# A change to a kernel

A Trainium2 kernel in raw Bass. Each change is traced through the code before it is run; then its result is given, and at the end why.

## The inputs

From the reference program:

~~~python
D_MODEL = 1024
BATCH = 1
SEQ = 512
DEPTH = 1
DEC_BATCH = 8
DEC_SEQ = 1
PAST_LEN = 2048
PAGE_SIZE = 128
N_HEADS = 16
HEAD_DIM = 64
N_KV_HEADS = 4
GROUP = N_HEADS // N_KV_HEADS
WINDOW = 128
BLOCK = 128
ROPE_THETA = 500000.0
ROPE_DIM = HEAD_DIM // 4
Q_WIDTH = N_HEADS * HEAD_DIM
KV_WIDTH = N_KV_HEADS * HEAD_DIM
POOL_WINDOWS = (2, 4, 8, 16)
POOL_GROUPS = 4
POOL_WIDTH = D_MODEL // 2
POOL_GROUP_DIM = POOL_WIDTH // POOL_GROUPS
POOL_STATE = max(POOL_WINDOWS) - 1
N_MEM = 256
MEM_HEADS = 4
MEM_HEAD_DIM = 64
MEM_WIDTH = MEM_HEADS * MEM_HEAD_DIM
N_BRANCHES = 3
IN_SIZES = (Q_WIDTH, KV_WIDTH, KV_WIDTH, POOL_WIDTH, MEM_WIDTH, N_BRANCHES * D_MODEL)
IN_WIDTH = sum(IN_SIZES)
N_EXPERT_GROUPS = 4
EXPERTS_PER_GROUP = 4
N_EXPERTS = N_EXPERT_GROUPS * EXPERTS_PER_GROUP
TOP_K_INNER = 2
D_EXPERT = 512
ALPHA = (2.0 * DEPTH) ** 0.25
BETA = (8.0 * DEPTH) ** -0.25
LN_EPS = 1e-5
kernel_name = 'hybrid_swa_pool_memxattn_hmoe_step'
~~~

The reference program's inputs, by name, type and shape:

~~~text
x_prompt: float32 [1, 512, 1024]
x_sample: float32 [8, 1, 1024]
cache_win_k: float32 [1, 8, 128, 4, 64]
cache_win_v: float32 [1, 8, 128, 4, 64]
state_pool: float32 [1, 8, 15, 512]
cache_mem_k: float32 [1, 8, 256, 4, 64]
cache_mem_v: float32 [1, 8, 256, 4, 64]
mem_prompt: float32 [1, 256, 1024]
w_in: float32 [1, 1024, 5376]
sinks: float32 [1, 16]
w_pool_mix: float32 [1, 4, 128, 128]
pool_scale: float32 [1, 512]
w_mem_k: float32 [1, 1024, 256]
w_mem_v: float32 [1, 1024, 256]
w_branch_a: float32 [1, 1024, 1024]
w_branch_b: float32 [1, 512, 1024]
w_branch_c: float32 [1, 256, 1024]
w_out: float32 [1, 1024, 1024]
ln1_g: float32 [1, 1024]
ln1_b: float32 [1, 1024]
w_group: float32 [1, 1024, 4]
b_group: float32 [1, 4]
w_router: float32 [1, 1024, 4, 4]
b_router: float32 [1, 4, 4]
w_gate: float32 [1, 16, 1024, 512]
w_up: float32 [1, 16, 1024, 512]
w_down: float32 [1, 16, 512, 1024]
ln2_g: float32 [1, 1024]
ln2_b: float32 [1, 1024]
~~~

## The kernel

This version passes the check below. Parts that the changes do not touch are left out, as marked.

~~~python
from contextlib import ExitStack
import concourse.bass as bass
from concourse import mybir
F32 = mybir.dt.float32
F32R = mybir.dt.float32r
I32 = mybir.dt.int32
ALU = mybir.AluOpType
ACT = mybir.ActivationFunctionType
AX = mybir.AxisListType
P = 128
D = 1024
KD = D // P
SEQ, NS = 512, 8
T = SEQ + NS
TH = T // 2
TT = 5
TR = T // TT
NB = SEQ // P
HD, NH, NKV, GRP = 64, 16, 4, 4
# ... lines 20 to 22 left out
PST = 15
NG, EG = 4, 4
NE = NG * EG
DE = 512
CAP = P
NOVER = 8
ALPHA = 2.0 ** 0.25
EPS = 1e-5
# ... lines 31 to 36 left out
MPW = MT // 2 * P
PW = 2048
C_ID, C_ROT, C_COS, C_SIN, C_MASK = 0, 128, 256, 776, 1296
C_POOL, C_UP, C_ONE, C_I4, C_I16, C_B1, C_TOK, C_BM, C_I8, C_END = (
    1552, 1616, 1720, 1848, 1852, 1868, 1884, 1889, 1897, 1905)
NCH = NE + NOVER
G_LT, G_BK, G_CH, G_ROW, G_END = 0, 256, 272, 272 + NCH + 1, 272 + NCH + 1 + CAP
Q_SINK, Q_SINKR, Q_PSC, Q_BIAS, Q_END = 0, 16, 17, 21, 41
def decoder_step(nc, a, o):
    ctx = ExitStack()
    with ctx:
        def sem(name):
            return ctx.enter_context(nc.semaphore(name))
        def at(name, offset, shape, dt=F32):
            return nc.alloc_sbuf_tensor_at(name, shape, dt, offset=offset)
        RING, X, Z, OAL = 16512, 74880, 109120, 142400
        OB, OC, ML, CON, PRM, VV, TAIL = 159040, 175680, 184000, 200640, 208320, 211200, 222464
        SL = MPW * 4
# ... lines 55 to 62 left out
        mhi = at("mhi", Z, [P, 8, T], F32R)
# ... lines 64 to 68 left out
        mlo = at("mlo", ML, [P, 8, T], F32R)
        con = at("con", CON, [P, C_END])
        prm = at("prm", PRM, [P, Q_END])
        wmix = at("wmix", PRM + 192, [P, 4, P])
        wrt = at("wrt", PRM + 192 + 2048, [P, KD, 20])
# ... lines 74 to 110 left out
        wohi = at("wohi", X, [P, KD, D], F32R)
        wolo = at("wolo", OAL, [P, KD, D], F32R)
        hall = at("hall", RING + 2 * SL, [TR, TT, D])
        xrow = [at(f"xrow{s}", RING + 2 * SL + 20480 + s * 4096, [TR, D]) for s in range(2)]
        ht = at("ht", RING + 2 * SL + 28672, [P, KD, TR])
        lng = at("lng", VV, [P, D])
        lnb = at("lnb", VV + 4096, [P, D])
# ... lines 118 to 146 stand in the diff
        dest = at("dest", K0 + 288, [P, NCH], I32)
        wslot = at("wslot", K0 + 384, [P, NCH])
        spare = at("spare", K0 + 480, [P, NCH])
        prow = at("prow", K0 + 576, [P, 1])
# ... lines 151 to 156 stand in the diff
            [RING + SL, RING, HALL + 20480, VV, HALL, HALL + MR] + [X + s * MR for s in range(6)])]
        assert (ZP + 3 + 2 * KD) % 2 == 1
        ehi = [at(f"ehi{s}", X + (6 + s) * MR, [P, PW], F32R) for s in range(3)]
# ... lines 160 to 173 left out
        ps = ctx.enter_context(nc.psum_tensor("ps", [P, 8, 512], F32))
        h_dram = nc.dram_tensor("h_dram", (T, D), F32, kind="Internal").ap()
        f_dram = nc.dram_tensor("f_dram", (T + P, D), F32, kind="Internal").ap()
        ident = con[:, C_ID:C_ID + P]
        upper = con[0:TR, C_UP:C_UP + TR]
        ones = con[0:TR, C_ONE:C_ONE + P]
        id_in, con_in, x_in, m_in = sem("id_in"), sem("con_in"), sem("x_in"), sem("m_in")
# ... lines 181 to 198 left out
        qs_ok, kt_ps, kt_ok, ks_ps = sem("qs_ok"), sem("kt_ps"), sem("kt_ok"), sem("ks_ps")
        sw_ps, sw_act, sw_dve = sem("sw_ps"), sem("sw_act"), sem("sw_dve")
# ... lines 201 to 206 stand in the diff
        ht_ps, ht_out, lg_ps, lg_out = sem("ht_ps"), sem("ht_out"), sem("lg_ps"), sem("lg_out")
        rc_in, rd, gd_ok, dist_ok, r_exp, both_ok, rank_ps, list_ok, over_ok = (sem(n) for n in (
            "rc_in", "rd", "gd_ok", "dist_ok", "r_exp", "both_ok", "rank_ps", "list_ok", "over_ok"))
        slot_ps, slot_ok, wslot_ok = sem("slot_ps"), sem("slot_ok"), sem("wslot_ok")
        eraw_in = [sem(f"eraw_in{s}") for s in range(ER)]
        ehi_ok, elo_ok, e_used = sem("ehi_ok"), sem("elo_ok"), sem("e_used")
        slc_seen = sem("slc_seen")
        slc_ok, xet_ps, xet_hi, xet_lo = (sem(n) for n in ("slc_ok", "xet_ps", "xet_hi", "xet_lo"))
        xe_in, y_sent = [sem(f"xe_in{q}") for q in range(2)], sem("y_sent")
# ... lines 216 to 240 left out
        def both_dims(src, n):
            return src.rearrange("p (a n) -> p a n", a=1).broadcast_to([TR, TT, n])
# ... lines 243 to 246 left out
        block = ctx.enter_context(nc.Block())
        @block.sync
        def _(sp):
# ... lines 250 to 262 left out
            sp.dma_start(con[:, P:C_END], a["consts"][:, P:C_END]).then_inc(con_in, 16)
# ... lines 264 to 269 stand in the diff
            with sp.Fori(1, ZP // 2) as i:
# ... lines 271 to 330 left out
            def expert_piece(n, s, src, first=False):
                if not first:
                    sp.wait_ge(ehi_ok, n + 1 - ER)
                    sp.wait_ge(elo_ok, n + 1 - ER)
                sp.dma_start(eraw[s][:, :], src).then_inc(eraw_in[s], 16)
            wg = a["w_gate"].rearrange("e (p h k) n -> e h p (k n)", h=2, k=4)
            wu = a["w_up"].rearrange("e (p h k) n -> e h p (k n)", h=2, k=4)
            wd = a["w_down"].rearrange("e (p h k) n -> e h p (k n)", h=2, k=2)
            def of(w, e, h):
                return w[bass.ds(e, 1), h].rearrange("a p n -> (a p) n")
            for n in range(2):
# ... lines 342 to 365 stand in the diff
                expert_piece(14 + n, 2 + n, wd[1, n])
# ... lines 367 to 406 left out
        def _(ac):
# ... lines 408 to 447 left out
            def mixed(g):
                ac.wait_ge(mix_ps, g + 1)
                ac.activation(halves(obhi[:, g, :]), pair(g % 2), ACT.Identity,
                              scale=prm[:, Q_PSC + g:Q_PSC + g + 1]).then_inc(mix_hi, 1)
            def memt(k):
# ... lines 453 to 459 stand in the diff
                for k in range(2):
# ... lines 461 to 573 left out
            def wo_split(j):
                n = N_O + j
                split(n, n % 2, PW, 16 * (n // 2 + 1), True,
                      out=wohi[:, 2 * j:2 * j + 2, :].rearrange("p k n -> p (k n)"))
# ... lines 578 to 593 left out
            merge(KD - 1, False)
# ... lines 595 to 616 stand in the diff
                    ac.wait_ge(e_used, n - 2)
                ac.activation(ehi[s % 3][:, :], eraw[s][:, :], ACT.Copy).then_inc(ehi_ok, 1)
# ... lines 619 to 634 left out
            def expert(i, odd, y=True, more=True):
# ... lines 636 to 646 left out
                if more:
# ... lines 648 to 660 stand in the diff
            esplit(4, 4, 16)
            esplit(5, 5, 16)
# ... lines 663 to 674 left out
                y_copy(NE - 2 + q, q, 6 * NE - 2 + 2 * q, 16 * (NE - 3 + q))
# ... lines 676 to 681 stand in the diff
                        xet(c)
# ... lines 683 to 701 left out
        def _(pe):
# ... lines 703 to 752 left out
            for g in range(4):
                for u in range(4):
# ... lines 755 to 761 stand in the diff
# ... lines 762 to 987 left out
            for g, (kind, b, h) in enumerate(groups):
# ... lines 989 to 1022 left out
# ... lines 1023 to 1068 stand in the diff
            for u in range(TT):
                last = pe.matmul(ps[0:TR, 7, (u + 1) * NE:(TT + 1) * NE].rearrange("p (t n) -> p t n", n=NE),
# ... lines 1071 to 1084 stand in the diff
                pe.wait_ge(xe_in[q], arrived)
# ... lines 1086 to 1148 left out
            expert(NE // 2 - 1, 1, more=False)
            hidt(NE - 1)
            down(NE - 1, 6 * NE - 2, (1, 2))
# ... lines 1152 to 1157 stand in the diff
# ... lines 1158 to 1165 left out
        def _(ve):
# ... lines 1167 to 1178 left out
            for k in range(KD):
# ... lines 1180 to 1182 left out
                ve.tensor_tensor(xlo[:, k * T:k * T + SEQ], ps[:, 4 + k % 4, :], xhi[:, k * T:k * T + SEQ].bitcast(F32),
                                 ALU.subtract).then_inc(xt_lo, 1)
            split(1, 1, PW, True)
            with ve.Fori(0, ZP // 2 - 1) as i:
# ... lines 1187 to 1193 stand in the diff
                ve.scalar_tensor_tensor(halves(oblo[:, k, :]), pair(k % 2), prm[:, Q_PSC + k:Q_PSC + k + 1],
                                        halves(obhi[:, k, :].bitcast(F32)), ALU.mult, ALU.subtract).then_inc(mix_lo, 1)
# ... lines 1196 to 1369 left out
            def wo_split(j):
                n = N_O + j
                split(n, n % 2, PW, True, out=wolo[:, 2 * j:2 * j + 2, :].rearrange("p k n -> p (k n)"),
                      hi=wohi[:, 2 * j:2 * j + 2, :].rearrange("p k n -> p (k n)"))
            def merge(i, more, first=False):
# ... lines 1375 to 1379 left out
                ve.tensor_tensor(halves(mval[:, :]), pair(0), halves(gate[0][:, :]), ALU.mult).then_inc(m_step, 1)
                if not more:
# ... lines 1382 to 1387 stand in the diff
                ve.wait_ge(gate_out, 3 * i + 3)
                ve.tensor_tensor(halves(gate[2][:, :]), pair(2), halves(gate[2][:, :]), ALU.mult).then_inc(m_step, 1)
                ve.wait_ge(m_step, 4 * i + 4)
# ... lines 1391 to 1393 left out
                ve.wait_ge(m_hi, i + 1)
                ve.tensor_tensor(mlo[:, bass.ds(i, 1), :].rearrange("p a c -> p (a c)"), mval[:, :],
# ... lines 1396 to 1406 stand in the diff
                ve.wait_ge(step, k + 2)
                ve.bn_aggr(ls[:, 12:14], ls[:, 0:12]).then_inc(step, 1)
                ve.wait_ge(step, k + 3)
                ve.tensor_scalar(ls[:, 14:15], ls[:, 13:14], EPS, None, ALU.add).then_inc(step, 1)
            def factor(n, ls, step, k):
                if n:
                    ve.wait_ge(step, k + n)
                if n == 0:
                    ve.reciprocal(ls[:, 16:17], ls[:, 15:16]).then_inc(step, 1)
                elif n == 1:
                    ve.tensor_scalar(ls[:, 17:18], ls[:, 16:17], ls[:, 16:17], ls[:, 14:15], ALU.mult, ALU.mult)\
                      .then_inc(step, 1)
                elif n == 2:
                    ve.tensor_scalar(ls[:, 19:20], ls[:, 17:18], -0.5, 1.5, ALU.mult, ALU.add).then_inc(step, 1)
                elif n == 3:
                    ve.tensor_scalar(ls[:, 18:19], ls[:, 19:20], ls[:, 16:17], None, ALU.mult).then_inc(step, 1)
# ... lines 1423 to 1464 stand in the diff
            link(ve.scalar_tensor_tensor(gk[:, :, :], gk[:, :, :], 100.0, i4, ALU.mult, ALU.add))
            link(ve.tensor_reduce(gi[:, :], gk[:, :, :], AX.X, ALU.min))
# ... lines 1467 to 1470 left out
            def best(value, index, onehot):
# ... lines 1472 to 1474 left out
                link(ve.tensor_reduce(index[:, :], cd[:, :, :], AX.X, ALU.min))
                link(ve.tensor_tensor(onehot, i16, over(index, NE), ALU.is_equal))
            best(m1, i1, picks[:, 0])
# ... lines 1478 to 1543 stand in the diff
                                 xethi[:, :, :].rearrange("p (a k) c -> p a (k c)", a=2).bitcast(F32), ALU.subtract)\
# ... lines 1545 to 1578 left out
            esplit(4, 4)
            esplit(5, 5)
# ... lines 1581 to 1586 stand in the diff
            expert(NE // 2 - 1, 0)
            expert(NE // 2 - 1, 1, False)
            hidt(NE - 1)
# ... lines 1590 to 1595 stand in the diff
                        xet(c)
# ... lines 1597 to 1641 left out
        def _(gp):
            gp.memset(xhi[:, KD * T:XPAD].bitcast(F32), 0.0).then_inc(pad_zero, 1)
            gp.memset(xlo[:, KD * T:XPAD].bitcast(F32), 0.0).then_inc(pad_zero, 1)
            gp.memset(kodd[:, :, :], 0.0).then_inc(pads, 1)
# ... lines 1646 to 1652 stand in the diff
            gp.wait_ge(st_out, 1)
            count = [0]
            def link(ins):
                count[0] += 1
                ins.then_inc(pool_step, 1)
                gp.wait_ge(pool_step, count[0])
# ... lines 1659 to 1710 left out
            def gather(c):
                q = c % 2
# ... lines 1713 to 1718 stand in the diff
                gp.sem_inc(slc_seen, 1)
# ... lines 1720 to 1736 left out
# ... lines 1737 to 1742 stand in the diff
                        gp.wait_ge(xe_in[0], 16 * j + 16 * (NE // 2))
# ... lines 1744 to 1766 left out
    half = HD // 8
# ... lines 1768 to 1859 left out
    for name, shape in outs.items():
# ... lines 1861 to 1864 left out
~~~

## The check

Each version is built for the chip and then run in the instruction-level simulator with its race detector on. The run must end, and the outputs must be finite and agree with the reference within bounds. A version can fail by a data race, a semaphore race, a deadlock, NaN or inf, wrong values, a read of memory that it has not written, or a refusal by the build. The simulator fills memory that was never written with NaN and refuses most reads of bytes that still belong to an earlier tile.

## Change 1, to the kernel above

~~~diff
--- before.py
+++ after.py
@@ -118,29 +118,33 @@
         lstat = [at(f"lstat{s}", VV + 8192 + s * 128, [P, 32]) for s in range(2)]
         R0 = ML
         K0 = VV + 8448
+        K1 = TAIL + 5120
+        gb16 = at("gb16", TAIL, [2 * KD, P])
+        wgb = at("wgb", K1, [P, 2, KD, 20])
+        brow = at("brow", K1 + 1280, [P, 20])
+        l1stat = [at(f"l1stat{t}", TAIL + t * 96, [P, 24]) for t in range(TT)]
         def rt(name, k, shape, dt=F32):
             return at(name, R0 + k * 320, shape, dt)
-        lg = at("lg", R0, [TR, TT, 20])
+        lg = at("lg", TAIL + 512, [TR, TT, 20])
         gm, gd, gs = rt("gm", 2, [TR, TT]), rt("gd", 3, [TR, TT, 4]), rt("gs", 4, [TR, TT])
         gi, gk = rt("gi", 5, [TR, TT]), rt("gk", 6, [TR, TT, 4])
         em, cd = rt("em", 7, [TR, TT, NE]), rt("cd", 8, [TR, TT, NE])
-        picks = at("picks", R0 + 9 * 320, [TR, 2, TT, NE])
+        picks = at("picks", K1, [TR, 2, TT, NE])
+        rankc = at("rankc", K1 + 640, [TR, TT, NE])
+        tokm = at("tokm", K1 + 1152, [TR, 2, TT])
         both = rt("both", 11, [TR, TT, NE])
         m1, m2, i1, i2 = (rt(n, 12 + k, [TR, TT]) for k, n in enumerate(("m1", "m2", "i1", "i2")))
         w12 = at("w12", K0, [TR, 2, TT])
-        rankb, past = rt("rankb", 16, [TR, TT, NE]), rt("past", 17, [TR, TT, NE])
         picked = at("picked", R0 + 18 * 320, [TR, 2, TT, NE])
         slotf = rt("slotf", 20, [TR, 2, TT])
-        nfull, place = rt("nfull", 21, [TR, 2, TT]), rt("place", 22, [TR, 2, TT])
-        oc, excl, base2, incl = (rt(n, 23 + k, [TR, NE]) for k, n in enumerate(("oc", "excl", "base2", "incl")))
-        ocl = at("ocl", R0 + 27 * 320, [TR, NE, NE])
-        ovf, ovi = rt("ovf", 31, [TR, 8, NE]), at("ovi", R0 + 33 * 320, [TR, 8])
+        oc, excl, incl = (at(n, K1 + 960 + 64 * i, [TR, NE]) for i, n in enumerate(("oc", "excl", "incl")))
+        tots = at("tots", K1 + 1216, [TR, NE])
+        ltri = at("ltri", TAIL + 4096, [TR, NE, NE])
+        ocl = at("ocl", K0 + 1216, [TR, NE, NE])
+        ovf, ovi = at("ovf", K0 + 1216, [TR, 8, NE]), at("ovi", K1 + 1280, [TR, 8])
         rcon = at("rcon", R0 + 34 * 320, [P, G_END])
-        atleast = at("atleast", R0 + 40 * 320, [TR, 2, TT, NCH + 1])
-        chunk = at("chunk", R0 + 44 * 320, [TR, 2, TT, NCH])
-        chunkr = at("chunkr", R0 + 47 * 320, [TR, 2, TT, NCH], F32R)
-        chunkw = at("chunkw", R0 + 40 * 320, [TR, 2, TT, NCH])
-        tokm = at("tokm", R0 + 50 * 320, [TR, 2, TT])
+        chunkr = at("chunkr", R0 + 47 * 320, [TR, 2, TT, NE], F32R)
+        chunkw = at("chunkw", R0 + 40 * 320, [TR, 2, TT, NE])
         rowhot = at("rowhot", TAIL, [TR, 2, TT, CAP], F32R)
         ove = at("ove", K0 + 128, [P, 16], I32)
         slots = at("slots", K0 + 192, [P, NCH], I32)
@@ -151,6 +155,13 @@
         pdiag = at("pdiag", K0 + 640, [P, P])
         eone = at("eone", K0 + 1152, [P, 1])
         MR = 8192
+        B0 = RING + 2 * SL
+        brank, bchunk, bpick = (at(n, B0 + 5120 + 320 * i, [TR, TT, NE]) for i, n in enumerate(("brank", "bchunk", "bpick")))
+        bpicked = at("bpicked", B0 + 6400, [TR, 2, TT, NE])
+        bplace, bidx = (at(n, B0 + 7040 + 64 * i, [TR, 2, TT]) for i, n in enumerate(("bplace", "bidx")))
+        bhot = at("bhot", B0, [TR, 2, TT, CAP], F32R)
+        bon, bonw = (at(n, B0 + 7168 + 320 * i, [TR, 2, TT, NOVER]) for i, n in enumerate(("bon", "bonw")))
+        bonr = at("bonr", B0 + 7808, [TR, 2, TT, NOVER], F32R)
         HALL = RING + 2 * SL
         ER = 12
         eraw = [at(f"eraw{s}", offset, [P, PW]) for s, offset in enumerate(
@@ -201,6 +212,7 @@
         sm_ps, sm_act, sm_dve = sem("sm_ps"), sem("sm_act"), sem("sm_dve")
         prod_ps, gate_out, m_step, m_val, m_hi, m_lo = (sem(n) for n in (
             "prod_ps", "gate_out", "m_step", "m_val", "m_hi", "m_lo"))
+        fold_ps, fold_ok = sem("fold_ps"), sem("fold_ok")
         ln_in, xrow_in = sem("ln_in"), [sem(f"xrow_in{s}") for s in range(2)]
         h_ps, h_sum, h_stat, h_root, h_fac, h_nrm, h_gain, h_done, h_last, h_sent = (sem(n) for n in (
             "h_ps", "h_sum", "h_stat", "h_root", "h_fac", "h_nrm", "h_gain", "h_done", "h_last", "h_sent"))
@@ -264,6 +276,8 @@
             sp.dma_start(prm[:, :], a["params"]).then_inc(con_in, 16)
             sp.dma_start(wmix[:, :, :], a["w_pool_mix"].rearrange("g c d -> c g d")).then_inc(con_in, 16)
             sp.dma_start(wrt[:, :, :], a["w_route"]).then_inc(con_in, 16)
+            for n, w in enumerate(("ln1_g", "ln1_b")):
+                sp.dma_start(gb16[KD * n:KD * n + KD, :], a[w].rearrange("a (k p) -> (a k) p", p=P)).then_inc(con_in, 16)
             sp.wait_ge(xt_lo, KD + 1)
             sp.wait_ge(xt_hi, KD + 1)
             sp.dma_start(pstate[:, :], a["state_pool"].rearrange("b r c -> (b r) c")).then_inc(st_in, 16)
@@ -342,24 +356,23 @@
                 sp.wait_ge(hi_split, N_O + 3 + n)
                 sp.wait_ge(lo_split, N_O + 3 + n)
                 expert_piece(n, n, wg[0, n], True)
-            sp.wait_ge(h_sum, TT)
+            sp.wait_ge(h_sum, TT + 1)
+            sp.dma_start(rcon[:, :], a["route_consts"]).then_inc(rc_in, 16)
             expert_piece(2, 2, wu[0, 0], True)
-            sp.dma_start(rcon[:, :], a["route_consts"]).then_inc(rc_in, 16)
             for n in range(2):
                 expert_piece(6 + n, 6 + n, wu[1, n], True)
+            expert_piece(8, 8, wd[0, 0], True)
             sp.wait_ge(h_done, TT - 1)
             sp.wait_ge(h_last, 2)
+            sp.wait_ge(h_sent, 16 * TT)
             expert_piece(3, 3, wu[0, 1], True)
-            sp.wait_ge(lg_ps, TT)
-            sp.wait_ge(h_sent, 16 * TT)
+            sp.wait_ge(xe_in[0], 16)
             for n in range(2):
                 expert_piece(4 + n, 4 + n, wg[1, n], True)
-            for n in range(2):
-                expert_piece(8 + n, 8 + n, wd[0, n], True)
+            expert_piece(9, 9, wd[0, 1], True)
             expert_piece(10, 10, wg[2, 0], True)
-            sp.wait_ge(slc_seen, 2)
+            expert_piece(11, 11, wg[2, 1], True)
             sp.dma_start(f_dram[0:T, :], h_dram).then_inc(f_init, 16)
-            expert_piece(11, 11, wg[2, 1], True)
             for n in range(2):
                 expert_piece(12 + n, n, wu[2, n])
             for n in range(2):
@@ -453,7 +466,7 @@
                 ac.wait_ge(xt_ps, KD + 2 + k)
                 ac.activation(mthi[:, 2 * k:2 * k + 2, :], ps[:, 4 + k, :].rearrange("p (k m) -> p k m", k=2),
                               ACT.Copy).then_inc(xt_hi, 1)
-            ac.wait_ge(con_in, 64)
+            ac.wait_ge(con_in, 96)
             for n in range(2):
                 for k in range(2):
                     mixed(2 * n + k)
@@ -595,22 +608,31 @@
             wo_split(2)
             wo_split(3)
             def turned(t):
-                ac.wait_ge(ht_ps, t + 1)
-                if t:
+                if t < TT - 1:
+                    ac.wait_ge(ht_ps, t + 1)
+                    if t:
+                        ac.wait_ge(lg_ps, t)
+                    ac.activation(ht[:, :, :].rearrange("p (a k) c -> p a (k c)", a=2), ps[:, 4:6, 0:4 * TR], ACT.Copy)\
+                      .then_inc(ht_out, 1)
+                else:
                     ac.wait_ge(lg_ps, t)
-                ac.activation(ht[:, :, :].rearrange("p (a k) c -> p a (k c)", a=2), ps[:, 4:6, 0:4 * TR], ACT.Copy)\
-                  .then_inc(ht_out, 1)
+                    for q in range(2):
+                        ac.wait_ge(ht_ps, t + q + 1)
+                        ac.activation(ht[:, 4 * q:4 * q + 4, :].rearrange("p k c -> p (k c)"), ps[:, 4 + q, 0:4 * TR],
+                                      ACT.Copy).then_inc(ht_out, 1)
+            def rooted(t):
+                ac.wait_ge(h_stat, 4 * t + 4)
+                ac.activation(l1stat[t][0:TR, 15:16], l1stat[t][0:TR, 14:15], ACT.Sqrt).then_inc(h_root, 1)
             for t in range(TT):
-                ls = lstat[t % 2][0:TR]
-                ac.wait_ge(h_stat, 4 * t + 4)
-                ac.activation(ls[:, 15:16], ls[:, 14:15], ACT.Sqrt).then_inc(h_root, 1)
+                ls = l1stat[t][0:TR]
+                if t < TT - 1:
+                    rooted(t)
+                turned(t)
+                if t == TT - 1:
+                    rooted(t)
                 ac.wait_ge(h_fac, 5 * t + 5)
                 ac.activation(hall[:, t, :], hall[:, t, :], ACT.Identity, bias=ls[:, 20:21], scale=ls[:, 18:19])\
                   .then_inc(h_nrm, 1)
-                if t == 0:
-                    continue
-                turned(t - 1)
-            turned(TT - 1)
             def esplit(n, s, arrived, first=False):
                 ac.wait_ge(eraw_in[s], arrived)
                 if not first:
@@ -648,13 +670,15 @@
                     xet(e + 1)
                 piece(e, 4)
                 piece(e, 5)
-            ac.wait_ge(h_ps, TT)
-            for n in range(3):
-                esplit(n, n, 16, True)
+            ac.wait_ge(h_ps, TT + 1)
+            esplit(0, 0, 16, True)
+            esplit(1, 1, 16, True)
             ac.wait_ge(gd_ok, 1)
             ac.activation(gd[:, :, :], gd[:, :, :], ACT.Exp).then_inc(r_exp, 1)
             ac.wait_ge(dist_ok, 1)
             ac.activation(m2[:, :], m2[:, :], ACT.Exp).then_inc(r_exp, 1)
+            ac.activation(eone[:, :], con[:, C_ONE:C_ONE + 1], ACT.Sigmoid)
+            esplit(2, 2, 16, True)
             xet(0)
             esplit(3, 3, 16)
             gated(0, 2)
@@ -676,6 +700,7 @@
             ac.wait_ge(over_ok, 1)
             n_over = ac.value_load(ove[0:1, 8:9], min_val=0, max_val=NOVER)
             with ac.If(n_over > 0):
+                ac.wait_ge(wslot_ok, 2)
                 with ac.Fori(0, NOVER) as j:
                     with ac.If(j < n_over):
                         n, c = 6 * j + 6 * NE, j + NE
@@ -755,7 +780,7 @@
                     last = pe.transpose(ps[:, 4 + g, u * P:u * P + P],
                                         mtok[:, u % 2, (2 * g + u // 2) * P:(2 * g + u // 2) * P + P], ident)
                 last.then_inc(xt_ps, 1)
-            pe.wait_ge(con_in, 64)
+            pe.wait_ge(con_in, 96)
             for g in range(4):
                 pe.wait_ge(pooled_in, g + 1)
                 if g < 2:
@@ -1023,46 +1048,94 @@
                 last.then_inc(o_ps, 1)
                 sample(g)
             merge(0, range(2, 6), True)
+            pe.wait_ge(con_in, 96)
+            pe.wait_ge(sw_act, 4)
+            pe.wait_ge(sw_dve, 12)
+            pe.transpose(ps[:, 7, 0:2 * KD], gb16[:, :], ident[0:2 * KD, 0:2 * KD]).then_inc(fold_ps, 1)
             with pe.Fori(1, KD) as i:
                 merge(i)
+            pe.wait_ge(fold_ok, 2)
+            for k in range(KD):
+                last = pe.matmul(ps[:, 7, 64:104].rearrange("p (u n) -> p u n", u=2), con[:, C_ONE:C_ONE + P],
+                                 wgb[:, :, k, :], start=k == 0, stop=k == KD - 1)
+            last.then_inc(fold_ps, 1)
+            def block(t, k):
+                for h in range(2):
+                    out = ps[0:TR, 2 * (t % 2) + h, :]
+                    mt = slice(t * TR, t * TR + TR)
+                    pe.matmul(out, mhi[:, k, mt], wohi[:, k, h * 512:h * 512 + 512], start=k == 0, stop=False)
+                    pe.matmul(out, mlo[:, k, mt], wohi[:, k, h * 512:h * 512 + 512], start=False, stop=False)
+                    last = pe.matmul(out, mhi[:, k, mt], wolo[:, k, h * 512:h * 512 + 512], start=False,
+                                     stop=k == KD - 1)
+                if k == KD - 1:
+                    last.then_inc(h_ps, 1)
             def project(t):
-                if t >= 2:
-                    pe.wait_ge(h_sum, t - 1)
+                pe.wait_ge(h_sum, t - 1)
                 for k in range(KD):
-                    if t == 0:
+                    block(t, k)
+            def first_two():
+                pe.wait_ge(m_hi, KD - 1)
+                pe.wait_ge(m_lo, KD - 1)
+                for k in range(KD):
+                    if k % 2 == 0:
                         pe.wait_ge(lo_split, N_O + k // 2 + 1)
-                    for h in range(2):
-                        out = ps[0:TR, 2 * (t % 2) + h, :]
-                        mt = slice(t * TR, t * TR + TR)
+                    if k == KD - 1:
+                        pe.wait_ge(m_hi, KD)
+                        pe.wait_ge(m_lo, KD)
+                    for t in range(2):
+                        if k == 0:
+                            pe.wait_ge(m_step, 4 * (KD - 1) + 1 + t)
+                        block(t, k)
+            def halves_of_last():
+                t = TT - 1
+                mt = slice(t * TR, t * TR + TR)
+                pe.wait_ge(h_sum, t - 1)
+                for h in range(2):
+                    out = ps[0:TR, 2 * (t % 2) + h, :]
+                    for k in range(KD):
+                        if h == 1 and k == KD - 3:
+                            logits(t - 1)
+                            turn(t, 0)
                         pe.matmul(out, mhi[:, k, mt], wohi[:, k, h * 512:h * 512 + 512], start=k == 0, stop=False)
                         pe.matmul(out, mlo[:, k, mt], wohi[:, k, h * 512:h * 512 + 512], start=False, stop=False)
                         last = pe.matmul(out, mhi[:, k, mt], wolo[:, k, h * 512:h * 512 + 512], start=False,
                                          stop=k == KD - 1)
-                last.then_inc(h_ps, 1)
-            def route(t):
-                if t < TT - 1:
-                    pe.wait_ge(h_done, t + 1)
+                    last.then_inc(h_ps, 1)
+                    if h == 0:
+                        logits(t - 2)
+                        turn(t - 1)
+            def turn(t, half=None):
+                if half is None:
+                    pe.wait_ge(h_sum, t + 1)
                 else:
-                    pe.wait_ge(h_last, 2)
+                    pe.wait_ge(h_sum, t + half + 1)
                 if t:
                     pe.wait_ge(ht_out, t)
-                for k in range(KD):
+                for k in range(KD) if half is None else range(4 * half, 4 * half + 4):
                     last = pe.transpose(ps[:, 4 + k // 4, (k % 4) * TR:(k % 4) * TR + TR],
                                         hall[:, t, k * P:k * P + P], ident[0:TR, 0:TR])
                 last.then_inc(ht_ps, 1)
+            def logits(t):
+                if t == 0:
+                    pe.wait_ge(fold_ok, 4)
                 pe.wait_ge(ht_out, t + 1)
                 for k in range(KD):
-                    last = pe.matmul(ps[0:TR, 6, t * 20:t * 20 + 20], ht[:, k, :], wrt[:, k, :],
+                    if t == TT - 1 and k == 4:
+                        pe.wait_ge(ht_out, TT + 1)
+                    last = pe.matmul(ps[0:TR, 6 if t == TT - 2 else 7, t * 20:t * 20 + 20], ht[:, k, :], wrt[:, k, :],
                                      start=k == 0, stop=k == KD - 1)
                 last.then_inc(lg_ps, 1)
-            pe.wait_ge(m_hi, KD)
-            pe.wait_ge(m_lo, KD)
-            project(0)
-            project(1)
-            for t in range(TT):
-                if t + 2 < TT:
-                    project(t + 2)
-                route(t)
+            first_two()
+            turn(0)
+            project(2)
+            logits(0)
+            turn(1)
+            project(3)
+            logits(1)
+            turn(2)
+            halves_of_last()
+            turn(TT - 1, 1)
+            logits(TT - 1)
             pe.wait_ge(both_ok, 1)
             flat = both[:, :, :].rearrange("p t n -> p (t n)")
             pe.matmul(ps[0:TR, 7, 0:TT * NE], upper, flat, start=True, stop=False, skip_group_check=True)
@@ -1071,14 +1144,15 @@
                                  ones[:, 0:TR], both[:, u:u + 1, :].broadcast_to([TR, TT - u, NE]),
                                  start=False, stop=u == TT - 1, skip_group_check=True)
             last.then_inc(rank_ps, 1)
-            pe.wait_ge(list_ok, 2)
             for n in range(2 * TT):
-                last = pe.matmul(ps[:, 6, P:P + NCH], rowhot[:, n // TT, n % TT, :], chunkr[:, n // TT, n % TT, :],
+                if n % TT == 0:
+                    pe.wait_ge(list_ok, n // TT + 1)
+                last = pe.matmul(ps[:, 6, P:P + NE], rowhot[:, n // TT, n % TT, :], chunkr[:, n // TT, n % TT, :],
                                  start=n == 0, stop=n == 2 * TT - 1)
             last.then_inc(slot_ps, 1)
             pe.wait_ge(list_ok, 3)
             for n in range(2 * TT):
-                last = pe.matmul(ps[:, 7, P:P + NCH], rowhot[:, n // TT, n % TT, :].bitcast(F32),
+                last = pe.matmul(ps[:, 7, P:P + NE], rowhot[:, n // TT, n % TT, :].bitcast(F32),
                                  chunkw[:, n // TT, n % TT, :], start=n == 0, stop=n == 2 * TT - 1)
             last.then_inc(slot_ps, 1)
             def xet(c, q, arrived, first=False):
@@ -1152,6 +1226,16 @@
             pe.wait_ge(over_ok, 1)
             n_over = pe.value_load(ove[0:1, 8:9], min_val=0, max_val=NOVER)
             with pe.If(n_over > 0):
+                pe.matmul(ps[:, 7, 3 * P:4 * P], con[:, C_ONE:C_ONE + P], pdiag[:, :], start=True, stop=True)\
+                  .then_inc(slot_ps, 1)
+                pe.wait_ge(list_ok, 4)
+                for n in range(2 * TT):
+                    pe.matmul(ps[:, 7, P:P + NOVER], bhot[:, n // TT, n % TT, :], bonr[:, n // TT, n % TT, :],
+                              start=n == 0, stop=n == 2 * TT - 1)
+                for n in range(2 * TT):
+                    last = pe.matmul(ps[:, 7, 2 * P:2 * P + NOVER], bhot[:, n // TT, n % TT, :].bitcast(F32),
+                                     bonw[:, n // TT, n % TT, :], start=n == 0, stop=n == 2 * TT - 1)
+                last.then_inc(slot_ps, 1)
                 with pe.Fori(0, NOVER) as j:
                     with pe.If(j < n_over):
                         n, c = 6 * j + 6 * NE, j + NE
@@ -1187,7 +1271,7 @@
                 for j in range(2):
                     split(2 * i + j + 2, j, PW)
             split(N_V, 0, PW)
-            ve.wait_ge(con_in, 64)
+            ve.wait_ge(con_in, 96)
             ve.tensor_scalar(nsink[:, :], prm[:, 0:17], -1.0, None, ALU.mult).then_inc(prep, 1)
             for k in range(4):
                 ve.wait_ge(mix_hi, k + 1)
@@ -1382,6 +1466,8 @@
                     wo_split(0)
                 ve.wait_ge(prod_ps, 5 * i + 5)
                 ve.tensor_tensor(halves(gate[1][:, :]), pair(1), halves(gate[1][:, :]), ALU.mult).then_inc(m_step, 1)
+                if not more:
+                    wo_split(1)
                 ve.wait_ge(m_step, 4 * i + 2)
                 ve.tensor_tensor(mval[:, :], mval[:, :], gate[1][:, :], ALU.add).then_inc(m_step, 1)
                 ve.wait_ge(piece_used, 2 * i + N_G + 2)
@@ -1396,11 +1482,20 @@
                                  mhi[:, bass.ds(i, 1), :].rearrange("p a c -> p (a c)").bitcast(F32),
                                  ALU.subtract).then_inc(m_lo, 1)
             merge(0, True, True)
+            ve.wait_ge(fold_ps, 1)
+            for n in range(2):
+                ve.tensor_tensor(wgb[:, n, :, :], wrt[:, :, :],
+                                 ps[:, 7, KD * n:KD * n + KD].rearrange("p (k a) -> p k a", a=1).broadcast_to([P, KD, 20]),
+                                 ALU.mult).then_inc(fold_ok, 1)
             with ve.Fori(1, KD - 1) as i:
                 merge(i, True)
             merge(KD - 1, False)
-            for j in range(1, 4):
+            for j in range(2, 4):
                 wo_split(j)
+            ve.wait_ge(fold_ps, 2)
+            ve.scalar_tensor_tensor(wrt[:, :, :], ps[:, 7, 64:84].rearrange("p (a n) -> p a n", a=1).broadcast_to([P, KD, 20]),
+                                    -1.0 / D, wgb[:, 0, :, :], ALU.mult, ALU.add).then_inc(fold_ok, 1)
+            ve.tensor_tensor(brow[:, :], ps[:, 7, 84:104], prm[:, Q_BIAS:Q_BIAS + 20], ALU.add).then_inc(fold_ok, 1)
             def spread(x, ls, step, k):
                 for h in range(2):
                     ve.bn_stats(ls[:, 6 * h:6 * h + 6], x[:, 512 * h:512 * h + 512]).then_inc(step, 1)
@@ -1423,42 +1518,67 @@
                 else:
                     ve.tensor_scalar(ls[:, 20:21], ls[:, 12:13], ls[:, 18:19], -1.0, ALU.mult, ALU.mult)\
                       .then_inc(step, 1)
-            for t in range(TT):
-                ve.wait_ge(xrow_in[t % 2], 16 * (t // 2 + 1) + 16 * (t == TT - 1))
+            count = [0]
+            def link(ins):
+                count[0] += 1
+                ins.then_inc(rd, 1)
+                ve.wait_ge(rd, count[0])
+            def logit(t):
+                ve.wait_ge(lg_ps, max(t + 1, TT - 2))
+                if t == TT - 1:
+                    ve.wait_ge(h_fac, 5 * t + 4)
+                count[0] += 1
+                ve.scalar_tensor_tensor(lg[:, t, :], ps[0:TR, 6 if t == TT - 2 else 7, 20 * t:20 * t + 20], l1stat[t][0:TR, 18:19], brow[0:TR, :],
+                                        ALU.mult, ALU.add).then_inc(rd, 1)
+            def summed(t, cols):
+                ve.scalar_tensor_tensor(hall[:, t, cols], xrow[t % 2][:, cols], ALPHA,
+                                        ps[0:TR, 2 * (t % 2):2 * (t % 2) + 2, :].rearrange("p a n -> p (a n)")[:, cols],
+                                        ALU.mult, ALU.add).then_inc(h_sum, 1)
+            def stats(x, ls, h):
+                ve.bn_stats(ls[:, 6 * h:6 * h + 6], x[:, 512 * h:512 * h + 512]).then_inc(h_stat, 1)
+            for t in range(TT - 1):
+                ve.wait_ge(xrow_in[t % 2], 16 * (t // 2 + 1))
                 ve.wait_ge(h_ps, t + 1)
-                ve.scalar_tensor_tensor(hall[:, t, :], xrow[t % 2][:, :], ALPHA,
-                                        ps[0:TR, 2 * (t % 2):2 * (t % 2) + 2, :].rearrange("p a n -> p (a n)"),
-                                        ALU.mult, ALU.add).then_inc(h_sum, 1)
+                summed(t, slice(0, D))
+                if t == 0:
+                    for c in range(2):
+                        ve.tensor_scalar(tokm[:, c, :], con[0:TR, C_TOK:C_TOK + TT], float(-T), None, ALU.add)
                 ve.wait_ge(h_sum, t + 1)
-                if t >= 2:
-                    ve.wait_ge(h_nrm, t - 1)
-                spread(hall[:, t, :], lstat[t % 2][0:TR], h_stat, 4 * t)
+                spread(hall[:, t, :], l1stat[t][0:TR], h_stat, 4 * t)
                 ve.wait_ge(h_root, t + 1)
                 for n in range(5):
-                    factor(n, lstat[t % 2][0:TR], h_fac, 5 * t)
-            x = hall[:, TT - 1, :]
-            ve.wait_ge(ln_in, 32)
-            ve.wait_ge(h_nrm, TT)
-            ve.tensor_tensor(x, x, lng[0:TR, :], ALU.mult).then_inc(h_last, 1)
-            ve.wait_ge(h_last, 1)
-            ve.tensor_tensor(x, x, lnb[0:TR, :], ALU.add).then_inc(h_last, 1)
+                    factor(n, l1stat[t][0:TR], h_fac, 5 * t)
+            t = TT - 1
+            x, ls = hall[:, t, :], l1stat[t][0:TR]
+            ve.wait_ge(xrow_in[t % 2], 16 * (t // 2 + 1) + 16)
+            for h in range(2):
+                ve.wait_ge(h_ps, t + h + 1)
+                summed(t, slice(512 * h, 512 * h + 512))
+                ve.wait_ge(h_sum, t + h + 1)
+                stats(x, ls, h)
+                if h == 0:
+                    for n in range(TT - 2):
+                        logit(n)
+            ve.wait_ge(h_stat, 4 * t + 2)
+            ve.bn_aggr(ls[:, 12:14], ls[:, 0:12]).then_inc(h_stat, 1)
+            ve.wait_ge(h_stat, 4 * t + 3)
+            ve.tensor_scalar(ls[:, 14:15], ls[:, 13:14], EPS, None, ALU.add).then_inc(h_stat, 1)
+            logit(TT - 2)
+            ve.wait_ge(h_root, t + 1)
+            for n in range(4):
+                factor(n, ls, h_fac, 5 * t)
+            factor(4, ls, h_fac, 5 * t)
+            logit(TT - 1)
+            ve.wait_ge(rd, count[0])
             def esplit(n, s, first=False):
                 ve.wait_ge(ehi_ok, n + 1)
                 if not first:
                     ve.wait_ge(e_used, n - 2)
                 ve.tensor_tensor(elo[s % 3][:, :], eraw[s][:, :], ehi[s % 3][:, :].bitcast(F32), ALU.subtract)\
                   .then_inc(elo_ok, 1)
-            count = [0]
-            def link(ins):
-                count[0] += 1
-                ins.then_inc(rd, 1)
-                ve.wait_ge(rd, count[0])
             def over(x, n):
                 return x[:, :].rearrange("p (t a) -> p t a", a=1).broadcast_to([TR, TT, n])
             i4, i16 = both_dims(con[0:TR, C_I4:C_I4 + 4], 4), both_dims(con[0:TR, C_I16:C_I16 + 16], 16)
-            ve.wait_ge(lg_ps, TT)
-            link(ve.tensor_tensor(lg[:, :, :], ps[0:TR, 6, 0:20 * TT].rearrange("p (t n) -> p t n", t=TT),
-                                  both_dims(prm[0:TR, Q_BIAS:Q_BIAS + 20], 20), ALU.add))
             link(ve.tensor_reduce(gm[:, :], lg[:, :, 0:4], AX.X, ALU.max))
             ve.tensor_tensor(gd[:, :, :], lg[:, :, 0:4], over(gm, 4), ALU.subtract).then_inc(gd_ok, 1)
             link(ve.tensor_tensor(gk[:, :, :], lg[:, :, 0:4], over(gm, 4), ALU.is_lt))
@@ -1478,66 +1598,93 @@
             link(ve.scalar_tensor_tensor(em[:, :, :], picks[:, 0], NEG, em[:, :, :], ALU.mult, ALU.add))
             best(m2, i2, picks[:, 1])
             ve.tensor_tensor(both[:, :, :], picks[:, 0], picks[:, 1], ALU.add).then_inc(both_ok, 1)
+            ve.wait_ge(ln_in, 32)
+            ve.wait_ge(h_nrm, TT)
+            ve.tensor_tensor(x, x, lng[0:TR, :], ALU.mult).then_inc(h_last, 1)
+            ve.wait_ge(h_last, 1)
+            ve.tensor_tensor(x, x, lnb[0:TR, :], ALU.add).then_inc(h_last, 1)
+            def wider(x, n):
+                return x.rearrange("p c (t a) -> p c t a", a=1).broadcast_to([TR, x.shape[1], TT, n])
+            def along(x, n, c=2):
+                return x.rearrange("p (c t n) -> p c t n", c=1, t=1).broadcast_to([TR, c, TT, n])
+            def twice(x):
+                return x[:, :, :].rearrange("p (a t) n -> p a t n", a=1).broadcast_to([TR, 2, TT, NE])
+            ve.wait_ge(rank_ps, 1)
+            rank = ps[0:TR, 7, 0:TT * NE].rearrange("p (t n) -> p t n", t=TT)
+            total = ps[0:TR, 7, TT * NE:TT * NE + NE]
+            link(ve.tensor_tensor(picked[:, :, :, :], picks[:, :, :, :],
+                                  rank.rearrange("p (a t) n -> p a t n", a=1).broadcast_to([TR, 2, TT, NE]), ALU.mult))
+            link(ve.tensor_reduce(slotf[:, :, :], picked[:, :, :, :], AX.X, ALU.add))
+            ve.tensor_tensor(chunkr[:, :, :, :], picks[:, :, :, :], wider(tokm[:, :, :], NE), ALU.mult)
+            ve.wait_ge(rc_in, 16)
+            row = rcon[0:TR, G_ROW:G_ROW + CAP]
+            for c in range(2):
+                ve.tensor_tensor(rowhot[:, c:c + 1, :, :], along(row, CAP, 1), wider(slotf[:, c:c + 1, :], CAP),
+                                 ALU.is_equal).then_inc(list_ok, 1)
             ve.tensor_tensor(m2[:, :], m2[:, :], m1[:, :], ALU.subtract).then_inc(dist_ok, 1)
-            esplit(0, 0, True)
-            ve.wait_ge(rc_in, 16)
-            for c in range(2):
-                ve.tensor_scalar(tokm[:, c, :], con[0:TR, C_TOK:C_TOK + TT], float(-T), None, ALU.add)
-            ve.tensor_tensor(pdiag[:, :], ident, rcon[:, G_ROW:G_ROW + CAP], ALU.mult)
+            link(ve.tensor_tensor(pdiag[:, :], ident, rcon[:, G_ROW:G_ROW + CAP], ALU.mult))
+            link(ve.tensor_reduce(prow[:, :], pdiag[:, :], AX.X, ALU.add))
+            ve.wait_ge(slot_ps, 1)
+            found = ps[:, 6, P:P + NE]
+            ve.tensor_scalar(slots[:, 0:NE], found, -1.0, float(T), ALU.min, ALU.add).then_inc(slot_ok, 1)
+            link(ve.tensor_scalar(spare[:, 0:NE], found, 0.0, prow[:, 0:1], ALU.is_ge, ALU.mult))
+            ve.scalar_tensor_tensor(dest[:, 0:NE], found, float(T), spare[:, 0:NE], ALU.add, ALU.add).then_inc(slot_ok, 1)
             ve.wait_ge(r_exp, 2)
             link(ve.tensor_reduce(gs[:, :], gd[:, :, :], AX.X, ALU.add))
             link(ve.tensor_scalar(m1[:, :], m2[:, :], 1.0, ALPHA, ALU.add, ALU.mult))
             link(ve.tensor_tensor(m1[:, :], m1[:, :], gs[:, :], ALU.mult))
-            ve.wait_ge(rank_ps, 1)
-            rank = ps[0:TR, 7, 0:TT * NE].rearrange("p (t n) -> p t n", t=TT)
-            total = ps[0:TR, 7, TT * NE:TT * NE + NE]
-            ve.reciprocal(w12[:, 0, :], m1[:, :])
-            ve.tensor_reduce(prow[:, :], pdiag[:, :], AX.X, ALU.add)
-            ve.tensor_tensor(rankb[:, :, :], rank, both_dims(con[0:TR, C_B1:C_B1 + NE], NE), ALU.add)
-            link(ve.tensor_scalar(oc[:, :], total, float(CAP), None, ALU.is_gt))
-            for m in range(2, TT):
-                link(ve.scalar_tensor_tensor(oc[:, :], total, float(CAP * m), oc[:, :], ALU.is_gt, ALU.add))
-            link(ve.tensor_tensor(ocl[:, :, :], oc[:, :].rearrange("p (a e) -> p a e", a=1).broadcast_to([TR, NE, NE]),
-                                  rcon[0:TR, G_LT:G_LT + NE * NE].rearrange("p (a e) -> p a e", a=NE), ALU.mult))
-            link(ve.tensor_reduce(excl[:, :], ocl[:, :, :], AX.X, ALU.add))
-            link(ve.scalar_tensor_tensor(base2[:, :], excl[:, :], float(CAP), rcon[0:TR, G_BK:G_BK + NE],
-                                         ALU.mult, ALU.add))
-            link(ve.scalar_tensor_tensor(past[:, :, :], rank, float(CAP), both_dims(base2[0:TR, :], NE),
-                                         ALU.is_ge, ALU.mult))
-            link(ve.tensor_tensor(past[:, :, :], past[:, :, :], rankb[:, :, :], ALU.add))
-            link(ve.tensor_tensor(picked[:, :, :, :], picks[:, :, :, :],
-                                  past[:, :, :].rearrange("p (a t) n -> p a t n", a=1).broadcast_to([TR, 2, TT, NE]),
-                                  ALU.mult))
-            link(ve.tensor_reduce(slotf[:, :, :], picked[:, :, :, :], AX.X, ALU.add))
-            def wider(x, n):
-                return x[:, :, :].rearrange("p c (t a) -> p c t a", a=1).broadcast_to([TR, 2, TT, n])
-            def along(x, n):
-                return x.rearrange("p (c t n) -> p c t n", c=1, t=1).broadcast_to([TR, 2, TT, n])
-            link(ve.tensor_tensor(atleast[:, :, :, :], wider(slotf, NCH + 1), along(rcon[0:TR, G_CH:G_CH + NCH + 1], NCH + 1),
-                                  ALU.is_ge))
-            link(ve.tensor_reduce(nfull[:, :, :], atleast[:, :, :, 1:NCH + 1], AX.X, ALU.add))
-            link(ve.scalar_tensor_tensor(place[:, :, :], nfull[:, :, :], -float(CAP), slotf[:, :, :], ALU.mult, ALU.add))
-            ve.tensor_tensor(rowhot[:, :, :, :], along(rcon[0:TR, G_ROW:G_ROW + CAP], CAP), wider(place, CAP),
-                             ALU.is_equal).then_inc(list_ok, 1)
-            link(ve.tensor_tensor(chunk[:, :, :, :], atleast[:, :, :, 0:NCH], atleast[:, :, :, 1:NCH + 1], ALU.subtract))
-            ve.tensor_tensor(chunkr[:, :, :, :], chunk[:, :, :, :], wider(tokm, NCH), ALU.mult).then_inc(list_ok, 1)
+            link(ve.reciprocal(w12[:, 0, :], m1[:, :]))
             link(ve.tensor_tensor(w12[:, 1, :], m2[:, :], w12[:, 0, :], ALU.mult))
-            ve.tensor_tensor(chunkw[:, :, :, :], chunk[:, :, :, :], wider(w12, NCH), ALU.mult).then_inc(list_ok, 1)
-            ve.wait_ge(slot_ps, 1)
-            found = ps[:, 6, P:P + NCH]
-            ve.tensor_scalar(slots[:, :], found, -1.0, float(T), ALU.min, ALU.add).then_inc(slot_ok, 1)
-            link(ve.tensor_scalar(spare[:, :], found, 0.0, prow[:, 0:1], ALU.is_ge, ALU.mult))
-            ve.scalar_tensor_tensor(dest[:, :], found, float(T), spare[:, :], ALU.add, ALU.add).then_inc(slot_ok, 1)
+            ve.tensor_tensor(chunkw[:, :, :, :], picks[:, :, :, :], wider(w12[:, :, :], NE), ALU.mult).then_inc(list_ok, 1)
+            link(ve.tensor_copy(rankc[:, :, :], rank))
+            link(ve.tensor_copy(tots[:, :], total))
+            esplit(0, 0, True)
+            ve.wait_ge(slot_ps, 2)
+            ve.tensor_copy(wslot[:, 0:NE], ps[:, 7, P:P + NE]).then_inc(wslot_ok, 1)
+            link(ve.tensor_copy(ltri[:, :, :], rcon[0:TR, G_LT:G_LT + NE * NE].rearrange("p (a e) -> p a e", a=NE)))
             esplit(1, 1, True)
-            ve.wait_ge(slot_ps, 2)
-            ve.tensor_copy(wslot[:, :], ps[:, 7, P:P + NCH]).then_inc(wslot_ok, 1)
             esplit(2, 2, True)
-            link(ve.tensor_tensor(incl[:, :], excl[:, :], oc[:, :], ALU.add))
-            link(ve.tensor_tensor(ovf[:, :, :], con[0:TR, C_I8:C_I8 + 8].rearrange("p (j a) -> p j a", a=1).broadcast_to([TR, 8, NE]),
-                                  incl[:, :].rearrange("p (a e) -> p a e", a=1).broadcast_to([TR, 8, NE]), ALU.is_ge))
-            link(ve.tensor_reduce(ovi[:, :], ovf[:, :, :], AX.X, ALU.add))
-            link(ve.tensor_scalar(ove[0:TR, 0:8], ovi[:, :], float(NE - 1), None, ALU.min))
-            ve.tensor_copy(ove[0:TR, 8:9], incl[:, NE - 1:NE]).then_inc(over_ok, 1)
+            def overflow_count():
+                link(ve.tensor_scalar(oc[:, :], tots[:, :], float(CAP), None, ALU.is_gt))
+                for m in range(2, TT):
+                    link(ve.scalar_tensor_tensor(oc[:, :], tots[:, :], float(CAP * m), oc[:, :], ALU.is_gt, ALU.add))
+                link(ve.tensor_tensor(ocl[:, :, :], oc[:, :].rearrange("p (a e) -> p a e", a=1).broadcast_to([TR, NE, NE]),
+                                      ltri[:, :, :], ALU.mult))
+                link(ve.tensor_reduce(excl[:, :], ocl[:, :, :], AX.X, ALU.add))
+                link(ve.tensor_tensor(incl[:, :], excl[:, :], oc[:, :], ALU.add))
+                link(ve.tensor_tensor(ovf[:, :, :],
+                                      con[0:TR, C_I8:C_I8 + 8].rearrange("p (j a) -> p j a", a=1).broadcast_to([TR, 8, NE]),
+                                      incl[:, :].rearrange("p (a e) -> p a e", a=1).broadcast_to([TR, 8, NE]), ALU.is_ge))
+                link(ve.tensor_reduce(ovi[:, :], ovf[:, :, :], AX.X, ALU.add))
+                link(ve.tensor_scalar(ove[0:TR, 0:8], ovi[:, :], float(NE - 1), None, ALU.min))
+                ve.tensor_copy(ove[0:TR, 8:9], incl[:, NE - 1:NE]).then_inc(over_ok, 1)
+            def overflow_lists():
+                link(ve.tensor_scalar(bchunk[:, :, :], rankc[:, :, :], float(CAP), None, ALU.is_ge))
+                for m in range(2, TT):
+                    link(ve.scalar_tensor_tensor(bchunk[:, :, :], rankc[:, :, :], float(CAP * m), bchunk[:, :, :], ALU.is_ge,
+                                                 ALU.add))
+                link(ve.scalar_tensor_tensor(brank[:, :, :], bchunk[:, :, :], float(-CAP), rankc[:, :, :], ALU.mult, ALU.add))
+                link(ve.tensor_tensor(bpicked[:, :, :, :], picks[:, :, :, :], twice(brank), ALU.mult))
+                link(ve.tensor_reduce(bplace[:, :, :], bpicked[:, :, :, :], AX.X, ALU.add))
+                link(ve.tensor_tensor(bpick[:, :, :], bchunk[:, :, :],
+                                      excl[:, :].rearrange("p (t n) -> p t n", t=1).broadcast_to([TR, TT, NE]), ALU.add))
+                link(ve.scalar_tensor_tensor(bpick[:, :, :], bchunk[:, :, :], 1.0, bpick[:, :, :], ALU.is_ge, ALU.mult))
+                link(ve.tensor_tensor(bpicked[:, :, :, :], picks[:, :, :, :], twice(bpick), ALU.mult))
+                link(ve.tensor_reduce(bidx[:, :, :], bpicked[:, :, :, :], AX.X, ALU.add))
+                link(ve.tensor_scalar(bidx[:, :, :], bidx[:, :, :], -1.0, None, ALU.add))
+                link(ve.tensor_tensor(bon[:, :, :, :], along(con[0:TR, C_I8:C_I8 + NOVER], NOVER), wider(bidx[:, :, :], NOVER),
+                                      ALU.is_equal))
+                ve.tensor_tensor(bonr[:, :, :, :], bon[:, :, :, :], wider(tokm[:, :, :], NOVER), ALU.mult)
+                ve.tensor_tensor(bonw[:, :, :, :], bon[:, :, :, :], wider(w12[:, :, :], NOVER), ALU.mult)
+                ve.wait_ge(slot_ps, 3)
+                ve.tensor_tensor(bhot[:, :, :, :], along(ps[0:TR, 7, 3 * P:4 * P], CAP), wider(bplace[:, :, :], CAP),
+                                 ALU.is_equal).then_inc(list_ok, 1)
+                ve.wait_ge(slot_ps, 4)
+                found, cols = ps[:, 7, P:P + NOVER], slice(NE, NCH)
+                ve.tensor_scalar(slots[:, cols], found, -1.0, float(T), ALU.min, ALU.add)
+                ve.tensor_copy(wslot[:, cols], ps[:, 7, 2 * P:2 * P + NOVER]).then_inc(wslot_ok, 1)
+                link(ve.tensor_scalar(spare[:, cols], found, 0.0, prow[:, 0:1], ALU.is_ge, ALU.mult))
+                ve.scalar_tensor_tensor(dest[:, cols], found, float(T), spare[:, cols], ALU.add, ALU.add).then_inc(slot_ok, 1)
             def xet(c):
                 ve.wait_ge(xet_hi, c + 1)
                 ve.tensor_tensor(xetlo[:, :, :].rearrange("p (a k) c -> p a (k c)", a=2), ps[:, 4:6, :],
@@ -1581,6 +1728,7 @@
             hidden(0, 4, True)
             xet(1)
             expert(0, 1)
+            overflow_count()
             with ve.Fori(1, NE // 2 - 1) as i:
                 expert(i, 0)
                 expert(i, 1)
@@ -1590,6 +1738,7 @@
             ve.wait_ge(over_ok, 1)
             n_over = ve.value_load(ove[0:1, 8:9], min_val=0, max_val=NOVER)
             with ve.If(n_over > 0):
+                overflow_lists()
                 with ve.Fori(0, NOVER) as j:
                     with ve.If(j < n_over):
                         n, c = 6 * j + 6 * NE, j + NE
@@ -1646,7 +1795,7 @@
             gp.memset(qsp[:, :, :, :, :], 0.0)
             gp.memset(cqp[:, :, :, :], 0.0).then_inc(pads, 1)
             gp.memset(mkt[:, :, :], 0.0).then_inc(pads, 1)
-            gp.wait_ge(con_in, 64)
+            gp.wait_ge(con_in, 96)
             gp.wait_ge(xt_hi, KD + 1)
             gp.wait_ge(xt_lo, KD + 1)
             gp.wait_ge(z_out, ZU + 4)
@@ -1713,6 +1862,8 @@
                 if c >= 2:
                     gp.wait_ge(xe_in[q], 16 * (c // 2))
                     gp.wait_ge(xet_ps, c - 1)
+                if c == 1:
+                    gp.wait_ge(xe_in[0], 16)
                 gp.indirect_dma_start(out=xe[q][:, :], out_offset=None, in_=h_dram,
                                       in_offset=bass.IndirectOffsetOnAxis(ap=slots[:, c:c + 1], axis=0))\
                   .then_inc(xe_in[q], 16)
@@ -1737,6 +1888,7 @@
             gp.wait_ge(over_ok, 1)
             n_over = gp.value_load(ove[0:1, 8:9], min_val=0, max_val=NOVER)
             with gp.If(n_over > 0):
+                gp.wait_ge(slot_ok, 3)
                 with gp.Fori(0, NOVER) as j:
                     with gp.If(j < n_over):
                         c = j + NE
~~~

### Trace

1. Hunks in order.
- Allocations: `gb16`, `l1stat`, `lg`, `ltri` go in TAIL. `wgb`, `brow`, `picks`, `rankc`, `tokm`, `oc/excl/incl`, `tots`, `ovi` go at K1. The `b*` lists go at B0, over `hall`.
- New semaphores `fold_ps`, `fold_ok`.
- SP: two more `con_in` loads; expert loads reordered, with waits on `h_sum` 6, `h_sent` 80, `xe_in[0]` 16; the `slc_seen` wait is removed.
- `con_in` waits become 96 on ACT, PE, DVE, GpSimd.
- ACT: `turned` moves before the normalisation; a Sigmoid is added; `wslot_ok` 2 is waited on.
- PE: fold transpose and matmul in bank 7; projection interleaved with `turn` and `logits`; overflow matmuls.
- DVE: fold, `summed`, `logit`, `tokm` writes, new routing, `overflow_count`, `overflow_lists`.
- GpSimd: waits on `xe_in[0]` 16 and `slot_ok` 3.

2. Space. TAIL=222464, K1=227584. `brow` at K1+1280 ends at 228944, below the 229376 (224 KiB) that the Trainium skill page "SBUF — State Buffer" gives. `rowhot` is 2·5·128·4=5120 bytes and ends exactly at K1. K0=219648, and `ocl` at K0+1216 ends at 221888, below TAIL. `bonr` ends at B0+8128, inside the 8192 of `eraw[4]`. The space fits.

3. `con_in`. Four loads of 16 plus two give 96, and all five printed waits ask for 96. An earlier user of `con_in` at 64 would be in left-out lines.

4. Aliases, byte ranges from K1:
- `wgb` 0–1280
- `picks` 0–640, `rankc` 640–960, `oc/excl/incl` 960–1152
- `tokm` 1152–1192, `tots` 1216–1280
- `brow` and `ovi` from 1280

From TAIL: `gb16` 0–512, `l1stat` 0–480, `lg` 512–912, `ltri` 4096–5120, `rowhot` 0–5120.

5. Is `l1stat` ordered after `gb16`'s reader? The PE transpose increments `fold_ps`, and DVE passes `ve.wait_ge(fold_ps, 1)` before any `spread`. That wait closes it. Earlier users of TAIL are in left-out lines.

6. Is the `tokm` write ordered after the readers of `wgb`? Bytes 1152–1192 lie in `wgb[:,1]`, written by DVE (`fold_ok` 2) and read by the PE matmul. DVE passes `fold_ps` 2, which covers both. `wgb[:,0]` is read by the `fold_ok` 3 instruction. `picks` is written after `lg_ps` waits that follow `pe.wait_ge(fold_ok, 4)`. Ordered.

7. Counts, TT=5. `h_ps`: `first_two` gives 1 and 2, `project(2)` 3, `project(3)` 4, the halves 5 and 6. `h_sum` mirrors this up to 6. `ht_ps`: turns 0–3 give 4, then 5 and 6. `ht_out` likewise. `lg_ps` reaches 5. `h_stat`: 16 after four tiles, two `stats` give 18 (`4*t+2`), then 19 and 20, and `rooted(4)` waits for 20.

8. Is there a cycle? ACT `turned(0)` needs `turn(0)`, which needs `h_sum` 1. `turned(1)` needs `lg_ps` 1; `logits(0)` needs `ht_out` 1 and `fold_ok` 4, both earlier. In the last tile, `logits(2)` needs `ht_out` 3 and `turn(3)` needs `h_sum` 4. `logits(3)` needs `ht_out` 4: ACT first normalises tile 2 (`h_fac` 15) and roots tile 3 (`h_stat` 16), neither of which needs later PE work. `turn(4,0)` needs `h_sum` 5, from `h_ps` 5. DVE's `logit(0..2)` need `lg_ps` 3, already issued. Each wait has a producer ahead of it, so the run proceeds.

9. `hall` and banks 4/5. ACT normalises `hall[:,t]` in place after `turned(t)` has passed `ht_ps` t+1 (t+2 for the last tile), which follows the transposes' reads. PE rewrites banks 4/5 after `ht_out` t. `turn(4,1)` writes bank 5 while ACT reads bank 4, a different bank. `ht` is rewritten after `lg_ps` t.

10. Banks 6/7. `logits(0..2)` write bank 7 after `fold_ok` 4, so the fold reads are complete. DVE reads them only after `lg_ps` 3. `logits(3)` goes to bank 6. `logits(4)` writes bank 7 after `ht_out` 6 ← `ht_ps` 6 ← `h_sum` 6. The `summed` that gives 6 is issued after `logit(0..2)`, but those increment `rd`, and no `rd` wait stands between. The chain rests on later-issued DVE completion. That is a possible PSUM conflict report, dependent on how the detector treats in-order completion. The fold transpose into bank 7 rests on `sw_act` 4 and `sw_dve` 12, whose producers are left out.

11. `brow` and `l1stat` reads in `logit`. `lg_ps` follows `fold_ok` 4, so `brow` is covered. For t<4 the `h_fac` waits inside `factor(4)` cover column 18; for t=4 the explicit `h_fac` 24 does. Closed.

12. `tokm` write to read. The two `tensor_scalar(tokm...)` carry no increment, and `chunkr` reads `tokm` far later. Before the change, the same shape of order existed: bare writes followed by a `link`. Here the later `spread` increments `h_stat` and DVE waits on it, an equivalent later-instruction wait. The Trainium skill page "VectorE: DVE Perf Modes" states that one intervening DVE op removes the stale read. Under that order, step 10's suspicion also closes, since `summed` completes behind the `logit` reads on the strict-FIFO queue.

13. `rowhot` overwrites `l1stat` and `lg`. ACT's last read of `l1stat[4]` is the normalisation; `ve.wait_ge(h_nrm, TT)` now stands before `rowhot`. `lg` readers: `gd` (on `gd_ok`) and linked ops, all earlier on DVE. `chunkr` has no increment and is covered by the following `list_ok` 1. `chunkr` sits in ML over `mlo`; `lg_ps` 5 follows the last projection matmul in PE order.

14. `ltri` (TAIL+4096..5120) overwrites `rowhot[:,1,3:5]`. PE's last read is the second slot group, and `ve.wait_ge(slot_ps, 2)` precedes the copy. Closed.

15. Bank 7 at the second slot group. PE writes `ps[:, 7, P:P + NE]` after `pe.wait_ge(list_ok, 3)`. `list_ok` 3 is incremented by the `chunkw` instruction. The next two DVE instructions are `link(ve.tensor_copy(rankc[:, :, :], rank))` and `link(ve.tensor_copy(tots[:, :], total))`, which read `ps[0:TR, 7, 0:80]` and `ps[0:TR, 7, 80:96]`. Both are issued after the increment that releases PE. No wait on `slot_ps` precedes them (it comes after `esplit(0, 0, True)`), and PE waits on nothing from `rd`. In the old code every `rank` and `total` read stood before `list_ok` 3. PE writes columns 128–143 on all 128 partitions; DVE reads partitions 0–103 of the same bank. The Trainium skill page "PSUM — Partial Sum Buffer" states that two engines in one bank × quadrant collide even at disjoint columns. These accesses are unordered on the main path, whatever the data.

16. Remaining places. `eraw[6..8]` in X load after `h_sum` 6, which follows `h_ps` 6. `eraw[3]` at VV waits on `h_done` 4 and `h_last` 2. `eraw[4]`, `eraw[5]` over `hall` load after `h_sent` 80. The removed `slc_seen` wait is replaced by `xe_in[0]` 16 before the `f_dram` copy. `m2` is read by ACT after `dist_ok` 1. The overflow lists over `eraw[4]` run only if `n_over > 0`; the waits guarding that slot's last readers are partly left out.

17. Weighing. The build and the counts hold on the printed lines. Step 15 shows PE's write and DVE's two reads of bank 7 released by the same increment with no order between them, met in every run before any overflow code. Step 10 is only possible and would be of the same kind. The forecast is a data race in the form of a PSUM bank conflict on bank 7; a pass would need the detector to compare bytes only.

Verdict before the run: it fails with a data race (chance of passing: 22 in 100).

### Result

The version failed with a data race.

~~~text
PsumBankConflict: PSUM bank conflict (core 0): PE WRITE(ps) and the earlier DVE READ(ps) both use PSUM bank 7, partitions 0-31, and nothing orders them: the earlier instruction is DVE instruction #401 and engine PE is only synchronized with DVE instructions through #400.
Prior Instruction I-5469 : DVE TensorCopy out=[dt.float32@rankc_138_set:[[80, 104], [1, 80]]] in=[dt.float32@ps_set+3584:[[4096, 104], [1, 80]]]  update:S[rd]++1
Current Instruction I-3826 :  PE Matmult wait:S[list_ok]>=3 out=[dt.float32@ps_set+3712:[[4096, 128], [1, 16]]] in=[dt.float32@chunkw_158_set:[[160, 104], [1, 16]], dt.float32@rowhot_159_set:[[1280, 104], [1, 128]]] start_tensor_calc=True stop_tensor_calc=False tile_size=(128, 128) tile_position=(0, 0) 
~~~

## Trying a fix

Step 15 found it: DVE #401 is the `rankc` copy, and `list_ok` 3, from #400, released the PE write to bank 7. The unordered `tots` copy has the same slip. Both copies must complete before the `chunkw` instruction that increments `list_ok` to 3.

~~~diff
--- before.py
+++ after.py
@@ -1636,7 +1636,7 @@
             link(ve.reciprocal(w12[:, 0, :], m1[:, :]))
             link(ve.tensor_tensor(w12[:, 1, :], m2[:, :], w12[:, 0, :], ALU.mult))
-            ve.tensor_tensor(chunkw[:, :, :, :], picks[:, :, :, :], wider(w12[:, :, :], NE), ALU.mult).then_inc(list_ok, 1)
             link(ve.tensor_copy(rankc[:, :, :], rank))
             link(ve.tensor_copy(tots[:, :], total))
+            ve.tensor_tensor(chunkw[:, :, :, :], picks[:, :, :, :], wider(w12[:, :, :], NE), ALU.mult).then_inc(list_ok, 1)
             esplit(0, 0, True)
             ve.wait_ge(slot_ps, 2)
~~~

Both bank 7 reads now finish through their `rd` waits before `list_ok` reaches 3, so PE's second slot group is ordered after them. Every count and address stays the same, and the copies depend only on `rank_ps` 1, so no cycle arises. The remaining risk is a second fault in the later expert or overflow code, notably the lists laid over `eraw[4]`, whose guards are partly left out. A pass is likelier than not. Chance of passing: 77 in 100.

The patched version passed the check.

The run confirms that both bank 7 reads now precede PE's second slot group; the patched version was not run on a chip. The patch cures the fault and keeps the change whole. The second slot group now also waits for the two copies. The try's "must" is too strong: copies placed after `ve.wait_ge(slot_ps, 2)` and before the `wslot` copy would be ordered against that group as well, and the group leaves columns 0 to 95 as they are. No other printed place shows the slip. The forecast's doubt about the lists over `eraw[4]` rests on left-out lines, and the pass does not show whether `n_over > 0` was met.

## Why change 1 failed

The rule comes from the Trainium skill page "PSUM — Partial Sum Buffer": two engines on one bank × quadrant collide even at disjoint columns, and the check applies the same rule. In the kernel before the change, every read of `rank` and `total` came before the instruction that completed PE's wait for the second slot group. By that page a chip raises `PSUM_COLLISION` and mostly returns wrong read data when the accesses overlap.

The trace in hindsight. Step 15 decided it. Two of its neighbouring statements are false as written. Step 15 says that no wait on `slot_ps` precedes the copies, but `ve.wait_ge(slot_ps, 1)` does; it covers only the first group, in bank 6, and the wait that would order the second group, for 2, comes later. Step 17 says that the same increment released PE's write and DVE's reads, but it releases only PE's write; the reads merely follow on DVE. Step 10 is false in "`logits(4)` writes bank 7 after `ht_out` 6": its first four matmuls wait only for `ht_out` 5, and the wait for 6 stands at `k == 4`. The order behind `h_sum` 6 still holds, because `turn(TT - 1, 1)` waits for `h_sum` 6 on PE just before `logits(4)`. The lines that steps 10 and 12 weighed (`logit` reads against `logits(4)`, the bare `tokm` writes) are unchanged in the patched version, so the checker accepts them; that settles nothing for the chip. Steps 3, 5, 10 and 16 rested partly on left-out lines.

To carry over. When a change adds or moves an access of one engine to a PSUM bank that another engine also uses, check that one access completes before the other starts. Here either the increment that releases PE's write comes after the DVE reads complete, or the reads wait for PE's write to complete. Disjoint columns give no protection within one bank × quadrant.
